# A change to a kernel

A Trainium2 kernel in raw Bass. Each change is traced through the code before it is run; then its result is given, and at the end why.

## The inputs

From the reference program:

~~~python
D_MODEL = 1024
BATCH = 1
SEQ = 256
DEPTH = 1
DEC_BATCH = 8
DEC_SEQ = 8
PAST_LEN = 2048
PAGE_SIZE = 128
SSD_INNER = 2 * D_MODEL
SSD_HEAD_DIM = 64
SSD_HEADS = SSD_INNER // SSD_HEAD_DIM
SSD_STATE = 128
SSD_GROUPS = 4
SSD_HPG = SSD_HEADS // SSD_GROUPS
CONV_K = 4
CONV_DIM = SSD_INNER + 2 * SSD_GROUPS * SSD_STATE
SSD_CHUNK = 128
GLA_HEADS = 4
GLA_KEY_DIM = D_MODEL // 2
GLA_VAL_DIM = D_MODEL
GLA_DK = GLA_KEY_DIM // GLA_HEADS
GLA_DV = GLA_VAL_DIM // GLA_HEADS
GLA_GATE_RANK = 16
GLA_TAU = 16.0
GLA_CHUNK = 64
N_EXPERTS = 16
N_EXPERT_GROUPS = 4
EXPERTS_PER_GROUP = N_EXPERTS // N_EXPERT_GROUPS
TOP_K = 2
EXPERT_FF = D_MODEL // 2
EPS = 1e-6
IN_SIZES = (SSD_INNER, CONV_DIM, SSD_HEADS, GLA_KEY_DIM, GLA_KEY_DIM, GLA_VAL_DIM, GLA_VAL_DIM,
            GLA_GATE_RANK, D_MODEL, D_MODEL)
IN_DIM = sum(IN_SIZES)
IN_OFFSETS = tuple(int(o) for o in np.cumsum(IN_SIZES)[:-1])
kernel_name = "hybrid_ssd_gla_moe_adaln_step"
~~~

The reference program's inputs, by name, type and shape:

~~~text
x_prompt: float32 [1, 256, 1024]
x_sample: float32 [8, 8, 1024]
c_prompt: float32 [1, 1024]
c_sample: float32 [8, 1024]
state_conv: float32 [1, 8, 3, 3072]
state_ssm: float32 [1, 8, 32, 64, 128]
state_gla: float32 [1, 8, 4, 128, 256]
w_ada: float32 [1, 1024, 6144]
b_ada: float32 [1, 6144]
norm1_w: float32 [1, 1024]
w_in: float32 [1, 1024, 10288]
conv_w: float32 [1, 4, 3072]
conv_b: float32 [1, 3072]
dt_bias: float32 [1, 32]
a_log: float32 [1, 32]
d_skip: float32 [1, 32]
ssd_norm_w: float32 [1, 2048]
w_ssd_br: float32 [1, 2048, 1024]
gla_gate_up: float32 [1, 16, 512]
gla_gate_b: float32 [1, 512]
gla_norm_w: float32 [1, 256]
w_gla_br: float32 [1, 1024, 1024]
merge_b: float32 [1, 2048]
w_out: float32 [1, 1024, 1024]
norm2_w: float32 [1, 1024]
w_router: float32 [1024, 16]
router_bias: float32 [16]
w_exp_gate: float32 [1, 16, 1024, 512]
w_exp_up: float32 [1, 16, 1024, 512]
w_exp_down: float32 [1, 16, 512, 1024]
final_norm_w: float32 [1024]
~~~

## The kernel

This version passes the check below. Parts that the changes do not touch are left out, as marked.

~~~python
from contextlib import ExitStack
import numpy as np
import concourse.bass as bass
from concourse import mybir
ALU = mybir.AluOpType
ACT = mybir.ActivationFunctionType
AX = mybir.AxisListType
F32 = mybir.dt.float32
U8 = mybir.dt.uint8
P = 128
D = 1024
KT = D // P
NP_, NS, ST = 256, 8, 8
NSAMP = NS * ST
T = NP_ + NSAMP
NSEQ = 1 + NS
QUAD = 32
HEADS, HD, NSTATE, GROUPS = 32, 64, 128, 4
PAIRS = HEADS // 2
PPG = PAIRS // GROUPS
GH, GDK, GDV = 4, 128, 256
RANK = 16
CONVK = 4
NX, NBC = 16, 8
NCONV = NX + NBC
E, EG, EPG = 16, 4, 4
# ... lines 27 to 32 stand in the diff
CH = 2048
# ... lines 34 to 42 left out
NV = V_DS + PAIRS
C_ONE = 0
C_EPS = C_ONE + P
C_QS = C_EPS + 1
C_ID = C_QS + NSEQ
# ... lines 48 to 51 left out
C_USD = C_US + P
# ... lines 53 to 59 stand in the diff
C_QE = C_YR + E
NC = C_QE + E
W_Z, W_X, W_B, W_C, W_DT, W_Q, W_K, W_V, W_R, W_GLR, W_GA, W_GB = (
    0, 2048, 4096, 4608, 5120, 5152, 5664, 6176, 7200, 8224, 8240, 9264)
def weight_order():
    def w_in(col, tiles):
# ... lines 66 to 90 left out
F_SLOT = [5, 9, 14, 18]
# ... lines 92 to 100 left out
def build(nc, d):
    ctx = ExitStack()
    with ctx:
        def sb(name, shape, dt=F32):
            return ctx.enter_context(nc.sbuf_tensor(name, shape, dt))
# ... lines 106 to 108 left out
        cst = sb("cst", [P, NC])
        lvw = sb("lvw", [P, len(MASKED) * T // 4], mybir.dt.int32)
        lvm = lvw[:, :].bitcast(U8).rearrange("p (l t) -> p l t", t=T)
        vec = sb("vec", [P, NV])
        hFw = sb("hF", [P, KT * T + 2 * ST])
        hF = hFw[:, 0:KT * T].rearrange("p (k t) -> p k t", t=T)
        regA = sb("regA", [P, 5632])
        qF = regA[:, 0:1280].rearrange("p (h t) -> p h t", t=T)
        kF = regA[:, 1280:2560].rearrange("p (h t) -> p h t", t=T)
        vT = regA[:, 2560:5632].rearrange("p (a c) -> p a c", a=3)
        zF = regA[:, 0:5120].rearrange("p (k t) -> p k t", t=T)
        oF = sb("oF", [P, KT, T])
# ... lines 121 to 123 left out
        xsFw = sb("xsF", [P, NX * T + 2 * ST + 512 + T])
        xsF = xsFw[:, 0:NX * T].rearrange("p (k t) -> p k t", t=T)
        bp = sb("bp", [P, 3 * 512 + 1280])
        bT = bp[:, 0:3 * 512].rearrange("p (a b) -> p a b", a=3)
        mod = sb("mod", [P, 48, NSEQ])
        modA = sb("modA", [P, KT, NSEQ])
        cF = sb("cF", [P, KT, NSEQ])
        scF = sb("scF", [P, KT, QUAD])
        rst = sb("rst", [P, T])
# ... lines 133 to 141 stand in the diff
        G = sb("G", [P, G_SIZE])
        adaS = sb("adaS", [P, 2, 256])
# ... lines 144 to 147 left out
            def take(self, *dims, part=P):
                n = int(np.prod(dims))
                a = self.region[0:part, self.at:self.at + n]
                self.at += n
                assert self.at <= self.width, (self.at, self.width)
                if len(dims) == 2:
                    a = a.rearrange("p (a b) -> p a b", a=dims[0])
                if len(dims) == 3:
                    a = a.rearrange("p (a b c) -> p a b c", a=dims[0], b=dims[1])
                return a
        gla = Carve(G, G_SIZE)
        gF = gla.take(GH, T)
        ebuf = gla.take(2, T)
        qk = gla.take(2, T)
        att = gla.take(2, T + P)
# ... lines 163 to 171 stand in the diff
        ext = gla.take(2, 348)
        cvo = gla.take(348)
        tmpx = Carve(xsF[:, :, :].rearrange("p k t -> p (k t)"), NX * T)
# ... lines 175 to 180 stand in the diff
        L = ssd.take(4, T).rearrange("p (b a) t -> p b a t", b=2)
# ... lines 182 to 206 left out
        moe.at = late.width
# ... lines 208 to 265 left out
        after = cst[:, C_R:C_R + P]
        ones = cst[:, C_ONE:C_ONE + P]
        reset = cst[:, C_RS:C_RS + T]
        upper_s = cst[:, C_US:C_US + P]
# ... lines 270 to 276 stand in the diff
        prio4 = cst[:, C_PR + 16:C_PR + 20]
        yrow = cst[:, C_YR:C_YR + E]
        eps = cst[:, C_EPS:C_EPS + 1]
# ... lines 280 to 287 left out
        s_ld0 = sem("s_ld0")
# ... lines 289 to 295 left out
        s_nsq = sem("s_nsq")
        s_nss = sem("s_nss")
        s_nsd = sem("s_nsd")
        s_nv = sem("s_nv")
        s_rst = sem("s_rst")
        s_ph = sem("s_ph")
        s_h = sem("s_h")
        s_hk = sem("s_hk")
        s_mp = sem("s_mp")
# ... lines 305 to 307 left out
        s_glrc = sem("s_glrc")
# ... lines 309 to 321 left out
        s_kdm = sem("s_kdm")
        s_kdt = sem("s_kdt")
        s_kdc = sem("s_kdc")
        s_o = sem("s_o")
        s_oc = sem("s_oc")
        s_gs = sem("s_gs")
        s_gsa = sem("s_gsa")
        s_gpf = sem("s_gpf")
        s_gpfc = sem("s_gpfc")
        s_sgi = sem("s_sgi")
        s_sgo = [sem("s_sgo0"), sem("s_sgo1")]
# ... lines 333 to 347 left out
        s_rd = sem("s_rd")
        s_ys = sem("s_ys")
# ... lines 350 to 381 left out
        s_x = sem("s_x")
# ... lines 383 to 407 left out
        s_hev = sem("s_hev")
# ... lines 409 to 431 left out
        def moe_chunk(eng, e, j, back=0):
# ... lines 433 to 447 left out
        def moe_used(eng, e, j, back=0):
# ... lines 449 to 461 left out
        class Chain:
            def __init__(self, eng, s, at=0):
                self.eng, self.s, self.n = eng, s, at
            def __call__(self, ins):
                ins.then_inc(self.s, 1)
                self.n += 1
            def wait(self):
                self.eng.wait_ge(self.s, self.n)
# ... lines 470 to 486 left out
        def _(sp):
# ... lines 488 to 491 left out
            def gla_in(hd):
                if hd:
# ... lines 494 to 508 stand in the diff
                    sp.wait_ge(s_gp, NL * GH)
                sp.dma_start(sn[:, q % 2], d["ss"][q]).then_inc(s_sin[q % 2], 16)
            def sums_in(q):
                if q >= 2:
# ... lines 513 to 523 stand in the diff
            def ssd_out(q):
                sp.wait_ge(s_sa, q + 1)
# ... lines 526 to 531 stand in the diff
            for s in range(N2 + LEAD):
# ... lines 533 to 537 left out
                if x == 26:
# ... lines 539 to 550 stand in the diff
                        gla_fin(hd)
# ... lines 552 to 645 left out
        def _(pe):
# ... lines 647 to 667 left out
            def ada_turn(c, out):
# ... lines 669 to 672 left out
                                   quads, start=True, stop=True)
# ... lines 674 to 682 stand in the diff
            pe.wait_ge(s_silc, 1)
            for c in range(8 + 3):
                if c < 8:
                    if c >= 2:
# ... lines 687 to 700 stand in the diff
            for hd in range(GH):
# ... lines 702 to 736 left out
            def kd_turn(hd):
                pe.wait_ge(s_kdm, 2 * hd + 1)
# ... lines 739 to 741 left out
                    pe.wait_ge(s_gpfc, hd)
# ... lines 743 to 755 stand in the diff
                    cols = slice(hd * GDV + v * P, hd * GDV + v * P + P)
                    o = b[2 + v]
                    pe.matmul(o[:, 0:P], vT[:, 0, cols], a[:, 0:P], start=True, stop=True)
# ... lines 759 to 779 stand in the diff
                mm.then_inc(s_gpf, 1)
# ... lines 781 to 793 left out
            def sums():
                pe.wait_ge(s_dtv, 4)
                pe.wait_ge(s_dtm, 1)
                pe.wait_ge(s_oc, 2 * GH)
# ... lines 798 to 802 left out
# ... lines 803 to 808 stand in the diff
# ... lines 809 to 822 left out
            def cb(g):
                if g == 0:
                    pe.wait_ge(s_slu, 2)
                    pe.wait_ge(s_oc, 2 * GH)
                else:
                    pe.wait_ge(s_sa, 4 * g - 2)
                for c0, win in windows(bcFw, g):
                    pe.matmul(b[3][c0:c0 + QUAD, NP_:T], win, bcF[:, 4 + g, NP_:T], start=True, stop=True,
                              tile_position=(0, c0))
                for c0, c1, rows in TT[:2]:
                    pe.matmul(b[3][:, c0:c1], bcF[:, g, c0:c1], bcF[:, 4 + g, c0:c1], start=True, stop=True)
# ... lines 834 to 847 stand in the diff
# ... lines 848 to 853 left out
                for hd in range(GH):
                    if s == F_SLOT[hd]:
                        kd_turn(hd)
# ... lines 857 to 865 stand in the diff
# ... lines 866 to 884 left out
            def x_turn(q):
# ... lines 886 to 893 left out
                for c0, win in windows(xsFw, q):
                    mm = pe.matmul(b[0][c0:c0 + QUAD, 2 * P:3 * P], win, ident, start=True, stop=True,
                                   tile_position=(0, c0))
                mm.then_inc(s_xt, 1)
            def state_read(q):
# ... lines 899 to 905 stand in the diff
# ... lines 906 to 911 left out
                mm.then_inc(s_rd, 1)
            x_turn(0)
            for q in range(PAIRS):
# ... lines 915 to 931 left out
                for t, (c0, c1, rows) in enumerate(TT):
# ... lines 933 to 939 stand in the diff
# ... lines 940 to 966 left out
            def tile(w, half, src, k0, first, last):
                for k in range(KT):
                    mm = pe.matmul(pj[half][:, 0:T], w[:, k, half * P:half * P + P], src[:, k0 + k, :],
                                   start=(first and k == 0), stop=(last and k == KT - 1), skip_group_check=True)
                mm.then_inc(s_used if half else s_first, 1)
# ... lines 972 to 1174 left out
        def level_of(j):
            hd, lv = divmod(j, NL)
            size = LEVELS[lv]
            return hd, lv, size, NP_ if size > ST else T
        def seqs(a):
            return a[:, NP_:T].rearrange("p (s t) -> p s t", t=ST)
# ... lines 1181 to 1189 stand in the diff
            act.wait_ge(s_set, 2)
            act.activation(scF[:, :, 0:NSEQ], cF[:, :, :], ACT.Silu).then_inc(s_silc, 1)
# ... lines 1192 to 1200 stand in the diff
                act.wait_ge(s_used, c + 1 if c < 8 else C_P2 + 2 * (c - 8) + 2)
                depth, dst = (2, adaS) if c >= 8 else (4, ada0)
                if c >= depth:
                    act.wait_ge(s_adt, c - depth + 1)
# ... lines 1205 to 1213 stand in the diff
                             (aex[:, :], d["a_log"].partition_broadcast(P)), (wr[:, :, 0:E], d["wr"]),
# ... lines 1215 to 1221 stand in the diff
                if g < 4:
                    act.activation(qF[:, g, :], src, ACT.Copy, scale=float(GDK) ** -0.5).then_inc(s_ev, 1)
                elif g < 8:
                    act.activation(kF[:, g - 4, :], src, ACT.Copy).then_inc(s_ev, 1)
# ... lines 1226 to 1266 left out
            for s in range(N2):
                for j in (2 * s, 2 * s + 1):
                    if j < NL * GH and j % NL:
                        hd, lv, size, n = level_of(j)
                        act.wait_ge(s_ge, 8 * hd + lv)
                        act.activation(ebuf[:, j % 2, 0:n], ebuf[:, j % 2, 0:n], ACT.Exp,
                                       scale=1.0 / TAU).then_inc(s_gexp, 1)
                if s in F_SLOT:
                    hd = F_SLOT.index(s)
                    act.wait_ge(s_kde, hd + 1)
                    act.activation(ekd, ekd, ACT.Exp, scale=1.0 / TAU).then_inc(s_kdx, 1)
                    if hd:
                        act.wait_ge(s_kdm, 2 * hd)
# ... lines 1280 to 1285 stand in the diff
                    if s == F_SLOT[hd] + 2:
# ... lines 1287 to 1293 stand in the diff
                        act.activation(gfin, b[4][:, 0:GDV], ACT.Copy).then_inc(s_gpfc, 1)
# ... lines 1295 to 1343 left out
            for q in range(PAIRS):
                before, afterwards = p3_tiles(q)
                if q + 1 < PAIRS:
# ... lines 1347 to 1353 stand in the diff
                    cols = slice(64 * j, 64 * j + 64)
                    act.activation(yS[:, q % 2, :, cols], b[1][:, 0:2 * P].rearrange("p (a c) -> p a c", a=2)[:, :, cols],
                                   ACT.Copy, scale=ecs[:, 2 * q + j:2 * q + j + 1]).then_inc(s_ys, 1)
# ... lines 1357 to 1359 left out
                act.activation(fin2[:, q % 2, :], b[0][:, 3 * P:4 * P], ACT.Copy).then_inc(s_pfc, 1)
# ... lines 1361 to 1380 left out
            for t in range(8):
                act.activation(rF[:, t, :], rF[:, t, :], ACT.Sigmoid,
                               bias=vec[:, V_MRG + t:V_MRG + 1 + t]).then_inc(s_sil, 1)
            for t in range(KT):
# ... lines 1385 to 1391 stand in the diff
            act.activation(combF, b[1][:, 0:T], ACT.Copy).then_inc(s_rqc, 1)
# ... lines 1393 to 1396 left out
            act.activation(scr[0:NSAMP, 2, :], b[0][0:NSAMP, 2 * E:3 * E], ACT.Sigmoid).then_inc(s_rta, 1)
# ... lines 1398 to 1473 left out
            for t, (c0, c1, rows) in enumerate(TT):
# ... lines 1475 to 1478 left out
                act.activation(ssq[0:rows, t:t + 1], ssq[0:rows, t:t + 1], ACT.Sqrt, bias=eps[0:rows, :],
                               scale=1.0 / D).then_inc(s_fsd, 1)
        @block.gpsimd
        def _(pool):
# ... lines 1483 to 1499 stand in the diff
            for s in range(N2 + 1):
# ... lines 1501 to 1513 left out
                if s in F_SLOT:
                    hd = F_SLOT.index(s)
                    if hd:
                        pool.wait_ge(s_kdt, hd)
                        pool.wait_ge(s_o, hd)
# ... lines 1519 to 1525 stand in the diff
                    if ct >= 2:
# ... lines 1527 to 1537 left out
                if s == 22:
                    pool.wait_ge(s_dtv, 4)
                    pool.tensor_tensor(dtm, dta[:, 2:3, :].to_broadcast([P, NS, HEADS]),
# ... lines 1541 to 1553 stand in the diff
                                       half_m.unsqueeze(2).to_broadcast([P, 2, HEADS]), ALU.mult).then_inc(s_dtm, 1)
# ... lines 1555 to 1557 left out
                hs = slice(2 * q, 2 * q + 2)
# ... lines 1559 to 1607 left out
        def masked_cb(dve, g):
            dve.wait_ge(s_cb, g + 1)
            o_ = cbm[:, g % 2, :]
            dve.tensor_tensor(o_[:, 0:NP_].rearrange("p (a c) -> p a c", a=2), b[3][:, 0:NP_].rearrange("p (a c) -> p a c", a=2),
                              upper.unsqueeze(1).to_broadcast([P, 2, P]), ALU.mult).then_inc(s_cbc, 1)
            dve.tensor_tensor(o_[:, NP_:T], b[3][:, NP_:T], upper_d, ALU.mult).then_inc(s_cbc, 1)
            dve.tensor_copy(o_[:, T:T + P], b[3][:, T:T + P]).then_inc(s_cbc, 1)
        @block.vector
# ... lines 1616 to 1621 stand in the diff
            for i in range(2):
# ... lines 1623 to 1634 stand in the diff
                nv.wait()
            def modulate(src):
# ... lines 1637 to 1650 stand in the diff
                                  ALU.add).then_inc(s_gxv, 1)
# ... lines 1652 to 1676 left out
            def merge(j):
# ... lines 1678 to 1694 left out
                m = lvm[:, MASKED.index(size), :]
                ins = dve.copy_predicated(a[:, 0:NP_], m[:, 0:NP_], bank[:, 0:NP_])
# ... lines 1697 to 1713 stand in the diff
                dst = bcF[:, ct, :] if ct < 8 else xsF[:, ct - 8, :]
                w = [vec[:, V_CW + i * NCONV + c:V_CW + i * NCONV + c + 1] for i in range(CONVK)]
# ... lines 1716 to 1734 left out
            for s in range(N2 + 1):
                for j in (2 * s - 2, 2 * s - 1):
                    if 0 <= j < NL * GH:
# ... lines 1738 to 1747 stand in the diff
                if s in F_SLOT:
                    hd = F_SLOT.index(s)
                    g_ = gF[:, hd, :]
                    if hd:
                        dve.wait_ge(s_kdm, 2 * hd)
                    dve.tensor_scalar(ekd[:, 0:NP_], g_[:, 0:NP_], g_[:, NP_ - 1:NP_], -1.0, ALU.subtract, ALU.mult)
                    dve.tensor_tensor(seqs(ekd), seqs(g_)[:, :, ST - 1:ST].to_broadcast([P, NS, ST]), seqs(g_),
                                      ALU.subtract).then_inc(s_kde, 1)
                for hd in range(GH):
# ... lines 1757 to 1769 stand in the diff
                    dve.wait_ge(s_dtp, 1)
                    dve.tensor_tensor(dtx[:, 0:2, :], b[0][:, 0:64].rearrange("p (a b) -> p a b", a=2),
                                      dtb[:, :].unsqueeze(1).to_broadcast([P, 2, HEADS]), ALU.add).then_inc(s_dtv, 1)
                    dve.tensor_tensor(dtx[:, 2, :], b[0][:, 64:96], dtb[:, :], ALU.add).then_inc(s_dtv, 1)
                if s == 22:
                    dve.wait_ge(s_dtv, 2)
                    dve.wait_ge(s_dta, 4)
                    dve.scalar_tensor_tensor(dtx, dtx, 0.0, dta, ALU.max, ALU.add).then_inc(s_dtv, 1)
# ... lines 1778 to 1780 left out
                if s == 23:
                    dve.wait_ge(s_cs, 1)
                    dve.tensor_copy(csT[:, 0:2, :], b[1][:, 0:64].rearrange("p (a b) -> p a b", a=2)).then_inc(s_dtv, 1)
# ... lines 1784 to 1790 stand in the diff
# ... lines 1791 to 1894 left out
            for t in range(8):
                dve.wait_ge(s_used if t % 2 else s_first, C_SSD + 2 * (t // 2) + 2)
                dve.wait_ge(s_sil, 6 + t)
# ... lines 1898 to 1904 stand in the diff
                            mod[:, 40:48, 1:].unsqueeze(3).to_broadcast([P, KT, NS, ST])).then_inc(s_gsx, 1)
            def residual(src, base, t, chain, tmp):
# ... lines 1907 to 1911 left out
                chain.wait()
# ... lines 1913 to 1916 left out
            mv.wait()
# ... lines 1918 to 1924 stand in the diff
                rt(ins)
                rt.wait()
# ... lines 1927 to 1986 left out
            with dve.If(few(dve)):
# ... lines 1988 to 1998 left out
                def one(e, v):
                    if not (isinstance(e, int) and e == 0):
                        turned(e, 1)
                    moe_used(dve, e, 3)
                    dve.wait_ge(s_esg, e + 1)
                    if not (isinstance(e, int) and e == 0):
                        dve.wait_ge(s_rd, PAIRS + e)
                    dve.tensor_tensor(actE, sgE, b[3][:, 0:WIDE], ALU.mult).then_inc(s_eac, 1)
                    if isinstance(e, int) and e == 0:
                        for t in range(1, XROWS // P):
                            copy_tokens(t)
                    else:
                        y_half(e, 1 - v, 1)
                def turned(e, back):
                    dve.wait_ge(s_rd, PAIRS + 1 - back + e)
                    if not (isinstance(e, int) and e == back):
                        moe_used(dve, e, 5, back + 1)
                    dve.tensor_copy(actT, b[4][:, 0:WIDE].rearrange("p (k c) -> p k c", k=BLOCKS)).then_inc(s_hev, 1)
# ... lines 2017 to 2059 left out
def constants():
# ... lines 2061 to 2078 left out
    c[:, C_USD:C_USD + NSAMP] = once[:, None] & (tok[:, None] // ST == s[None, :] // ST) & (tok[:, None] <= s[None, :])
    for j in range(2):
        mine = once & (tok // ST % 2 == j)
# ... lines 2082 to 2088 stand in the diff
    c[:, C_EPS] = EPS
    c[:, C_QE:C_QE + E] = i[:, None] % QUAD == np.arange(E)
# ... lines 2091 to 2098 left out
def kernel(**inputs):
# ... lines 2100 to 2107 left out
    w_in, ada = a["w_in"][0], cols(a["w_ada"][0])
    gla, out = cols(a["w_gla_br"][0]), cols(a["w_out"][0])
# ... lines 2110 to 2133 left out
    vec = np.concatenate([
# ... lines 2135 to 2137 left out
    cst, lvm = constants()
    arrays = {
# ... lines 2140 to 2147 stand in the diff
        "ss": a["state_ssm"][0].reshape(NS, PAIRS, P, NSTATE).transpose(1, 3, 0, 2),
# ... lines 2149 to 2166 left out
    sp = o["ssm_p"].transpose(0, 2, 1).reshape(1, 1, HEADS, HD, NSTATE)
# ... lines 2168 to 2170 left out
    return tuple(np.ascontiguousarray(v) for v in outs_)
~~~

## The check

Each version is built for the chip and then run in the instruction-level simulator with its race detector on. The run must end, and the outputs must be finite and agree with the reference within bounds. A version can fail by a data race, a semaphore race, a deadlock, NaN or inf, wrong values, a read of memory that it has not written, or a refusal by the build. The simulator fills memory that was never written with NaN and refuses most reads of bytes that still belong to an earlier tile.

## Change 1, to the kernel above

~~~diff
--- before.py
+++ after.py
@@ -27,6 +27,8 @@
 EPS = 1e-6
 TOP = 2
 CAP = 96
+ROUNDS = 2
+STEP_PAIRS = [0, 2, 1, 3]
 XROWS = TOP * T
 TAU = 16.0
 R = 6
@@ -53,7 +55,7 @@
 C_RSS = C_USD + NSAMP
 C_SEL = C_RSS + P
 C_SEQ = C_SEL + 2 * NSAMP
-C_SEQS = C_SEQ + NS
+C_SEQS = C_SEQ + ROUNDS * 2
 C_M2 = C_SEQS + NS
 C_PR = C_M2 + 2
 C_YR = C_PR + 16 + 4
@@ -133,9 +135,9 @@
         cvs = sb("cvs", [P, NCONV, NS * 3])
         ncv = sb("ncv", [P, NCONV, NSEQ * 3])
         wdt = sb("wdt", [P, KT, HEADS])
-        wgl = sb("wgl", [P, KT, RANK])
-        gup = xsFw[0:RANK, NX * T + 2 * ST:NX * T + 2 * ST + 512]
-        glr = xsFw[0:RANK, NX * T + 2 * ST + 512:]
+        wgl = sb("wgl", [P, KT, QUAD])
+        gup = xsFw[0:P, NX * T + 2 * ST:NX * T + 2 * ST + 512]
+        glr = xsFw[0:P, NX * T + 2 * ST + 512:]
         dtb = sb("dtb", [P, HEADS])
         aex = sb("aex", [P, HEADS])
         G_SIZE = 9900
@@ -163,9 +165,9 @@
         kd = gla.take(T)
         ekd = gla.take(T)
         eg = gla.take(NSAMP)
-        qg = gla.take(NSAMP)
+        qg = gla.take(NSAMP + 2 * ST)
         kdT = gla.take(2, P)
-        kdm = gla.take(NS, P)
+        vm = gla.take(ROUNDS, 2 * GDV)
         sgi = gla.take(NS, GDV)
         sgo = gla.take(2, 2, GDV)
         gfin = gla.take(GDV)
@@ -175,6 +177,9 @@
         gx = tmpx.take(GH, T)
         gax = tmpx.take(GH, T)
         vst = tmpx.take(2, T)
+        tmpx.at = 14 * T
+        oS = tmpx.take(2, GDV)
+        kds = tmpx.take(P)
         ssd = Carve(G, G_SIZE)
         sn = ssd.take(2, NS, P)
         so = ssd.take(2, NS, P)
@@ -270,7 +275,7 @@
         upper_d = cst[:, C_USD:C_USD + NSAMP]
         after_s = cst[:, C_RSS:C_RSS + P]
         pick = cst[:, C_SEL:C_SEL + 2 * NSAMP].rearrange("p (a t) -> p a t", a=2)
-        seqm = cst[0:NSAMP, C_SEQ:C_SEQ + NS]
+        seq4 = cst[0:NSAMP, C_SEQ:C_SEQ + ROUNDS * 2]
         seqs_m = cst[:, C_SEQS:C_SEQS + NS]
         half_m = cst[:, C_M2:C_M2 + 2]
         prio16 = cst[:, C_PR:C_PR + 16]
@@ -494,15 +499,16 @@
                     sp.wait_ge(s_o, hd)
                     sp.wait_ge(s_gsa, 8 * hd)
                 sp.dma_start(sgi, d["sg"][hd]).then_inc(s_sgi, 16)
-            def gla_out(hd, bp):
-                sp.wait_ge(s_gsa, 8 * hd + 2 * bp + 2)
-                sp.dma_start(d["sg_new"][hd, :, 2 * bp:2 * bp + 2], sgo[:, bp % 2]).then_inc(s_sgo[bp % 2], 16)
+            def gla_out(hd, n):
+                bp = STEP_PAIRS[n]
+                sp.wait_ge(s_gsa, 8 * hd + 2 * n + 2)
+                sp.dma_start(d["sg_new"][hd, :, 2 * bp:2 * bp + 2], sgo[:, n % 2]).then_inc(s_sgo[n % 2], 16)
             def gla_fin(hd):
                 sp.wait_ge(s_gpfc, hd + 1)
                 sp.dma_start(d["gla_p"][hd], gfin).then_inc(s_pst, 16)
             def ssd_in(q):
                 if q >= 2:
-                    sp.wait_ge(s_rd, q - 1)
+                    sp.wait_ge(s_rd, GH + q - 1)
                     sp.wait_ge(s_sm, q - 1)
                 else:
                     sp.wait_ge(s_onv, 13)
@@ -513,11 +519,11 @@
                     sp.wait_ge(s_y, q - 1)
                 else:
                     sp.wait_ge(s_csd, 16)
-                    sp.wait_ge(s_gs, 4 * GH)
+                    sp.wait_ge(s_gs, ROUNDS * GH)
                     sp.wait_ge(s_gsa, 8 * GH)
                     sp.wait_ge(s_gpf, GH)
                     sp.wait_ge(s_kdm, 2 * GH)
-                    sp.wait_ge(s_kdc, 2 * GH)
+                    sp.wait_ge(s_kdc, 3 * GH)
                 sp.dma_start(L[:, q % 2].rearrange("p a t -> p (a t)"),
                              d["csd"][2 * q:2 * q + 2].rearrange("a t -> (a t)").partition_broadcast(P)
                              ).then_inc(s_csb[q % 2], 16)
@@ -526,6 +532,8 @@
                 sp.dma_start(d["ss_new"][q], so[:, q % 2]).then_inc(s_sout[q % 2], 16)
                 sp.wait_ge(s_pfc, q + 1)
                 sp.dma_start(d["ssm_p"][q], fin2[:, q % 2]).then_inc(s_pf_out[q % 2], 16)
+            sp.dma_start(cst[:, 0:C_ID], d["cst"][:, 0:C_ID]).then_inc(s_x, 16)
+            sp.dma_start(oF[:, :, :], d["x"]).then_inc(s_x, 16)
             for i in range(C_P2):
                 load(i)
             gla_in(0)
@@ -539,12 +547,11 @@
                     sums_in(0)
                     sums_in(1)
                 for hd in range(GH):
-                    if x == F_SLOT[hd] + 2:
+                    if x == F_SLOT[hd] + 3:
                         gla_out(hd, 0)
-                    if x == F_SLOT[hd] + 3:
                         gla_out(hd, 1)
+                    if x == F_SLOT[hd] + 4:
                         gla_out(hd, 2)
-                    if x == F_SLOT[hd] + 4:
                         gla_out(hd, 3)
                         if hd + 1 < GH:
                             gla_in(hd + 1)
@@ -674,9 +681,7 @@
                 mm.then_inc(s_adt, 1)
             def norm_sums(n, src):
                 pe.wait_ge(s_nsq, n)
-                for k in range(KT):
-                    mm = pe.matmul(b[0][:, 0:T], ones, src[:, k, :], start=(k == 0), stop=(k == KT - 1))
-                mm.then_inc(s_nss, 1)
+                pe.matmul(b[0][:, 0:T], ones, src, start=True, stop=True).then_inc(s_nss, 1)
             def h_ready(n):
                 pe.wait_ge(s_h, n)
                 pe.wait_ge(s_mp, KT * n)
@@ -687,14 +692,16 @@
                         pe.wait_ge(s_adc, c - 1)
                     ada(c, b[2 + c % 2])
                 if c >= 3:
-                    pe.wait_ge(s_ld0, 16 * 3)
+                    pe.wait_ge(s_x, 16 * 2)
                     ada_turn(c - 3, b[5][:, 2 * NSEQ * (c - 3):2 * NSEQ * (c - 2)])
-                if c == 5:
-                    norm_sums(1, hF)
+                if c == 3:
+                    norm_sums(4, hF[:, 0, :])
             h_ready(1)
             pe.wait_ge(s_ld1, 16 * 2)
             for k in range(KT):
-                mm = pe.matmul(b[1][0:RANK, 0:T], wgl[:, k, :], hF[:, k, :], start=(k == 0), stop=(k == KT - 1))
+                q = k % 4 * QUAD
+                mm = pe.matmul(b[1][q:q + QUAD, 0:T], wgl[:, k, :], hF[:, k, :], start=(k < 4), stop=(k >= 4),
+                               tile_position=(0, q), skip_group_check=True)
             mm.then_inc(s_glr, 1)
             proj(0)
             pe.wait_ge(s_glrc, 1)
@@ -743,13 +750,21 @@
                 for t, (c0, c1, rows) in enumerate(TT):
                     mm = pe.transpose(b[4][0:rows, t * P:t * P + P], kd[:, c0:c1], ident)
                 mm.then_inc(s_kdt, 1)
+            def gla_read(hd):
+                pe.wait_ge(s_kdc, 3 * hd + 2)
+                pe.wait_ge(s_kdm, 2 * hd + 2)
+                pe.wait_ge(s_sgi, 16 * (hd + 1))
+                for c in range(4):
+                    mm = pe.matmul(b[4][QUAD * c:QUAD * c + QUAD, :], qg[:, 2 * ST * c:2 * ST * c + QUAD],
+                                   sgi[:, 2 * c:2 * c + 2, :].rearrange("p a c -> p (a c)"), start=True, stop=True,
+                                   tile_position=(0, QUAD * c))
+                mm.then_inc(s_rd, 1)
             def gla_o(hd):
                 a = att[:, hd % 2, :]
                 pe.wait_ge(s_gcp, NL * (hd + 1))
-                pe.wait_ge(s_kdm, 2 * hd + 2)
-                pe.wait_ge(s_sgi, 16 * (hd + 1))
                 if hd:
                     pe.wait_ge(s_oc, 2 * hd)
+                    pe.wait_ge(s_gsa, 8 * hd)
                 else:
                     pe.wait_ge(s_gxv, 4)
                 for v in range(2):
@@ -759,21 +774,25 @@
                     pe.matmul(o[:, P:2 * P], vT[:, 0, cols], a[:, 320:448], start=True, stop=False)
                     pe.matmul(o[:, P:2 * P], vT[:, 1, cols], a[:, P:2 * P], start=False, stop=True)
                     pe.matmul(o[:, NP_:T], vT[0:NSAMP, 2, cols], a[0:NSAMP, NP_:T], start=True, stop=True)
-                    for s in range(NS):
-                        mm = pe.matmul(o[:, NP_ + ST * s:NP_ + ST * s + ST], sgi[:, s, v * P:v * P + P],
-                                       qg[:, ST * s:ST * s + ST], start=False, stop=True,
-                                       skip_group_check=True)
+                pe.wait_ge(s_ys, hd + 1)
+                for v in range(2):
+                    for j in range(2):
+                        mm = pe.matmul(b[2 + v][:, NP_:T], oS[:, j, v * P:v * P + P], pick[:, j, :], start=False,
+                                       stop=True, skip_group_check=True)
                 mm.then_inc(s_o, 1)
-            def gla_state(hd, bp):
-                pe.wait_ge(s_kdc, 2 * hd + 2)
-                if bp:
-                    pe.wait_ge(s_gsa, 8 * hd + 2 * bp)
-                for j in range(2):
-                    mm = pe.matmul(b[4][:, j * GDV:(j + 1) * GDV], kdm[0:NSAMP, 2 * bp + j, :],
-                                   vT[0:NSAMP, 2, hd * GDV:(hd + 1) * GDV], start=True, stop=True)
+            def gla_state(hd, r):
+                pe.wait_ge(s_kdc, 3 * hd + 3)
+                pe.wait_ge(s_oc, 2 * hd + 2)
+                if r:
+                    pe.wait_ge(s_gsa, 8 * hd + 4)
+                for i in range(2):
+                    rows = slice(QUAD * i, QUAD * i + QUAD)
+                    mm = pe.matmul(b[2 + i], kds[rows, :], vm[rows, r, :], start=True, stop=True,
+                                   tile_position=(QUAD * i, 0))
                 mm.then_inc(s_gs, 1)
             def gla_prompt(hd):
-                pe.wait_ge(s_gsa, 8 * hd + 8)
+                pe.wait_ge(s_ys, hd + 1)
+                pe.wait_ge(s_kdc, 3 * hd + 1)
                 for t in range(2):
                     mm = pe.matmul(b[4][:, 0:GDV], kdT[:, t, :], vT[:, t, hd * GDV:(hd + 1) * GDV],
                                    start=(t == 0), stop=(t == 1))
@@ -803,6 +822,7 @@
                 pe.matmul(w[:, 160:192], ones, dta[:, 1, :], start=False, stop=True)
                 pe.matmul(w[:, 192:224], after_s, dta[:, 2, :], start=True, stop=True)
                 pe.matmul(w[:, 224:480], ones, dtm.rearrange("p a b -> p (a b)"), start=True, stop=True)
+                pe.wait_ge(s_gsa, 8 * GH)
                 pe.matmul(b[2][0:HEADS, 0:P], dta[:, 0, :], upper, start=True, stop=True)
                 pe.matmul(b[2][0:HEADS, P:2 * P], dta[:, 1, :], upper, start=True, stop=True)
                 pe.matmul(b[2][0:HEADS, NP_:T], dta[:, 2, :], upper_d, start=True, stop=True).then_inc(s_cs, 1)
@@ -834,14 +854,11 @@
                 pe.matmul(b[3][:, T:T + P], bcF[:, g, 0:P], bcF[:, 4 + g, P:2 * P],
                           start=True, stop=True).then_inc(s_cb, 1)
             for s in range(N2):
-                for hd in range(GH):
-                    if s == F_SLOT[hd] + 3:
-                        gla_state(hd, 2)
                 proj(16 + s)
                 for hd in range(GH):
+                    if s == F_SLOT[hd] + 1:
+                        gla_read(hd)
                     if s == F_SLOT[hd] + 2:
-                        gla_state(hd, 0)
-                    if s == F_SLOT[hd] + 4:
                         gla_prompt(hd)
                 if s % 2:
                     pe.wait_ge(s_mod, 1 + s // 2)
@@ -857,9 +874,9 @@
                     if s == F_SLOT[hd] + 1:
                         gla_o(hd)
                     if s == F_SLOT[hd] + 2:
+                        gla_state(hd, 0)
+                    if s == F_SLOT[hd] + 3:
                         gla_state(hd, 1)
-                    if s == F_SLOT[hd] + 3:
-                        gla_state(hd, 3)
                 if s == 20:
                     dt_proj()
                 if s == 22:
@@ -899,7 +916,7 @@
                 g = q // PPG
                 if q:
                     pe.wait_ge(s_sa, q)
-                    pe.wait_ge(s_ys, 2 * q)
+                    pe.wait_ge(s_ys, GH + 2 * q)
                 else:
                     pe.wait_ge(s_csa, 4)
                     pe.wait_ge(s_dtv, 6)
@@ -933,7 +950,7 @@
                     for j in range(2):
                         pe.matmul(b[4][64 * j:64 * j + 64, c0:c1], x_[:, t, 64 * j:64 * j + 64],
                                   L[:, q % 2, j, c0:c1], start=True, stop=True)
-                pe.wait_ge(s_ys, 2 * q + 2)
+                pe.wait_ge(s_ys, GH + 2 * q + 2)
                 for j in range(2):
                     pe.matmul(b[4][:, NP_:T], yS[:, q % 2, j, :], pick[:, j, :], start=False, stop=True,
                               skip_group_check=True)
@@ -1181,9 +1198,7 @@
         @block.scalar
         def _(act):
             act.dma_start(cF[:, :, :], d["c"]).then_inc(s_ldc, 16)
-            for dst, src in ((oF[:, :, :], "x"), (vec[:, :], "vec")):
-                act.dma_start(dst, d[src]).then_inc(s_ld0, 16)
-            act.dma_start(cst[:, 0:C_ID], d["cst"][:, 0:C_ID]).then_inc(s_ld0, 16)
+            act.dma_start(vec[:, :], d["vec"]).then_inc(s_ld0, 16)
             for dst, src in ((wgl[:, :, :], d["wgl"]), (gup[:, :], d["gup"])):
                 act.dma_start(dst, src).then_inc(s_ld1, 16)
             act.wait_ge(s_ldc, 16)
@@ -1192,9 +1207,9 @@
             def root(n):
                 act.wait_ge(s_nss, n)
                 act.activation(rst[:, :], b[0][:, 0:T], ACT.Sqrt, bias=eps, scale=1.0 / D).then_inc(s_nsd, 1)
-            def shift(n, base):
+            def shift(base):
                 for k in range(KT):
-                    act.wait_ge(s_hk, KT * (n - 1) + k + 1)
+                    act.wait_ge(s_hk, k + 1)
                     act.activation(hF[:, k, 0:NP_], hF[:, k, 0:NP_], ACT.Identity,
                                    bias=mod[:, base + k, 0:1]).then_inc(s_mp, 1)
             def ada_copy(c, src):
@@ -1205,9 +1220,13 @@
                 act.activation(dst[:, c % depth, :], src[:, 0:256], ACT.Copy).then_inc(s_adc, 1)
             for c in range(8):
                 ada_copy(c, b[2 + c % 2])
-                if c == 6:
+                if c == 3:
                     root(1)
-            shift(1, 0)
+            act.wait_ge(s_nv, 1)
+            act.wait_ge(s_rst, 2)
+            for k in range(KT // 2):
+                act.activation(hF[:, k, 0:NP_], oF[:, k, 0:NP_], ACT.Identity, bias=mod[:, k, 0:1],
+                               scale=modA[:, k, 0:1]).then_inc(s_mp, 1)
             act.dma_start(cst[:, C_ID:], d["cst"][:, C_ID:]).then_inc(s_ld3, 16)
             for dst, src in ((lvw[:, :], d["lvm"]), (cvs[:, :, :], d["cvs"]), (wdt[:, :, :], d["wdt"]),
                              (dtb[:, :], d["dt_bias"].partition_broadcast(P)),
@@ -1215,7 +1234,7 @@
                              (rb[:, :], d["router_bias"].partition_broadcast(P))):
                 act.dma_start(dst, src).then_inc(s_ld2, 16)
             act.wait_ge(s_glr, 1)
-            act.activation(glr[:, :], b[1][0:RANK, 0:T], ACT.Copy).then_inc(s_glrc, 1)
+            act.activation(glr[:, :], b[1][:, 0:T], ACT.Copy).then_inc(s_glrc, 1)
             def evac(g):
                 tile_done(act, g)
                 src = pj[g % 2][:, 0:T]
@@ -1280,6 +1299,12 @@
                         act.wait_ge(s_gsa, 8 * hd)
                     act.activation(eg, gF[:, hd, NP_:T], ACT.Exp, scale=1.0 / TAU).then_inc(s_kdx, 1)
                 evac(16 + s)
+                if s - 1 in F_SLOT:
+                    hd = F_SLOT.index(s - 1)
+                    act.wait_ge(s_rd, hd + 1)
+                    if hd:
+                        act.wait_ge(s_o, hd)
+                    act.activation(oS, b[4][:, :].rearrange("p (a c) -> p a c", a=2), ACT.Copy).then_inc(s_ys, 1)
                 if s % 2:
                     ada_copy(8 + s // 2, b[5])
                 for hd in range(GH):
@@ -1287,7 +1312,6 @@
                         act.wait_ge(s_o, hd + 1)
                         for v in range(2):
                             act.activation(oF[:, 2 * hd + v, :], b[2 + v][:, 0:T], ACT.Copy).then_inc(s_oc, 1)
-                    if s == F_SLOT[hd] + 4:
                         act.wait_ge(s_gpf, hd + 1)
                         if hd:
                             act.wait_ge(s_pst, 16 * hd)
@@ -1347,7 +1371,7 @@
                     sum_exp(q + 1)
                 for t in before:
                     evac(48 + t)
-                act.wait_ge(s_rd, q + 1)
+                act.wait_ge(s_rd, GH + q + 1)
                 if q >= 2:
                     act.wait_ge(s_y, q - 1)
                 for j in range(2):
@@ -1385,7 +1409,7 @@
                 act.wait_ge(s_mxv, 24 + 3 * t + 3)
                 act.activation(hF[:, t, :], x2[:, t, :], ACT.Square).then_inc(s_sq, 1)
             root(2)
-            shift(2, 24)
+            shift(24)
             act.wait_ge(s_set, 9)
             act.activation(spare, eps, ACT.Sigmoid)
             act.wait_ge(s_rtq, 1)
@@ -1483,17 +1507,19 @@
             def modulate(n, src, shift):
                 h_ = hF[:, :, NP_:T]
                 hs = h_.rearrange("p k (s t) -> p k s t", t=ST)
-                ph = Chain(pool, s_ph, 2 * (n - 1))
-                pool.wait_ge(s_rst, n)
+                ph = Chain(pool, s_ph, n - 1)
+                pool.wait_ge(s_rst, n + 1)
                 pool.wait_ge(s_nv, n)
-                ph(pool.tensor_tensor(h_, src[:, :, NP_:T], rst[:, NP_:T].unsqueeze(1).to_broadcast([P, KT, NSAMP]),
-                                      ALU.mult))
-                ph.wait()
-                ph(pool.tensor_tensor(hs, hs, modA[:, :, 1:].unsqueeze(3).to_broadcast([P, KT, NS, ST]), ALU.mult))
+                xs = src[:, :, NP_:T]
+                if n == 2:
+                    ph(pool.tensor_tensor(h_, xs, rst[:, NP_:T].unsqueeze(1).to_broadcast([P, KT, NSAMP]), ALU.mult))
+                    ph.wait()
+                    xs = h_
+                xs = xs.rearrange("p k (s t) -> p k s t", t=ST)
+                ph(pool.tensor_tensor(hs, xs, modA[:, :, 1:].unsqueeze(3).to_broadcast([P, KT, NS, ST]), ALU.mult))
                 ph.wait()
                 pool.tensor_tensor(hs, hs, mod[:, shift:shift + 8, 1:].unsqueeze(3).to_broadcast([P, KT, NS, ST]),
                                    ALU.add).then_inc(s_h, 1)
-            pool.wait_ge(s_ld0, 16 * 3)
             modulate(1, oF, 0)
             pool.wait_ge(s_ld3, 16)
             pool.wait_ge(s_ld2, 16 * 7)
@@ -1519,7 +1545,7 @@
                     pool.wait_ge(s_kdx, 2 * hd + 1)
                     pool.tensor_tensor(kd, kF[:, hd, :], ekd, ALU.mult).then_inc(s_kdm, 1)
                     pool.wait_ge(s_kdx, 2 * hd + 2)
-                    pool.tensor_tensor(qg, qF[:, hd, NP_:T], eg, ALU.mult).then_inc(s_kdm, 1)
+                    pool.tensor_tensor(qg[:, 0:NSAMP], qF[:, hd, NP_:T], eg, ALU.mult).then_inc(s_kdm, 1)
                 ct = s - 8
                 if 0 <= ct < NCONV:
                     c = chan(ct)
@@ -1541,13 +1567,13 @@
                                        seqs_m.unsqueeze(2).to_broadcast([P, NS, HEADS]), ALU.mult).then_inc(s_dtm, 1)
             for q in range(PAIRS):
                 if q == 0:
-                    pool.wait_ge(s_gs, 4 * GH)
+                    pool.wait_ge(s_gs, ROUNDS * GH)
                     pool.wait_ge(s_o, GH)
                     for i in range(2):
                         pool.wait_ge(s_sgo[i], 16 * 8)
                     pool.wait_ge(s_pst, 16 * GH)
                     pool.wait_ge(s_cvd, 5 * NCONV)
-                    pool.wait_ge(s_kdc, 2 * GH)
+                    pool.wait_ge(s_kdc, 3 * GH)
                     pool.wait_ge(s_gsa, 8 * GH)
                     pool.wait_ge(s_csa, 4)
                     pool.tensor_tensor(wm, wdec[:, 3:4, :].to_broadcast([P, 2, HEADS]),
@@ -1616,6 +1642,7 @@
         def _(dve):
             nv = Chain(dve, s_nv)
             st = Chain(dve, s_set)
+            dve.memset(qg[:, NSAMP:], 0.0)
             st(dve.memset(scF[:, :, :], 0.0))
             st(dve.memset(wr[:, :, :], 0.0))
             st(dve.memset(dtx, 0.0))
@@ -1623,12 +1650,10 @@
                 st(dve.memset(ext[:, i, 0:3], 0.0))
             for wide, n in ((hFw, KT * T), (bcFw, NBC * T), (xsFw, NX * T)):
                 st(dve.memset(wide[:, n:n + 2 * ST], 0.0))
-            def norm(n, src=None):
-                if src is not None:
-                    dve.tensor_tensor(hF[:, :, :], src, src, ALU.mult).then_inc(s_nsq, 1)
+            def norm(n, done):
                 dve.wait_ge(s_nsd, n)
                 dve.reciprocal(rst[:, :], rst[:, :]).then_inc(s_rst, 1)
-                dve.wait_ge(s_rst, n)
+                dve.wait_ge(s_rst, done)
             def scales(base, w):
                 nv(dve.scalar_tensor_tensor(modA[:, :, :], mod[:, base:base + 8, :], 1.0,
                                             vec[:, w:w + 8].unsqueeze(2).to_broadcast([P, KT, NSEQ]), ALU.add, ALU.mult))
@@ -1637,14 +1662,25 @@
                 for k in range(KT):
                     dve.scalar_tensor_tensor(hF[:, k, 0:NP_], src[:, k, 0:NP_], modA[:, k, 0:1], rst[:, 0:NP_],
                                              ALU.mult, ALU.mult).then_inc(s_hk, 1)
-            dve.wait_ge(s_ld0, 16 * 3)
-            norm(1, oF[:, :, :])
+            dve.wait_ge(s_x, 16 * 2)
+            sq = Chain(dve, s_nsq)
+            sq(dve.tensor_tensor(hF[:, :, :], oF[:, :, :], oF[:, :, :], ALU.mult))
+            for n in (4, 2, 1):
+                sq.wait()
+                sq(dve.tensor_tensor(hF[:, 0:n, :], hF[:, 0:n, :], hF[:, n:2 * n, :], ALU.add))
+            norm(1, 1)
+            dve.tensor_tensor(oF[:, :, :], oF[:, :, :], rst[:, :].unsqueeze(1).to_broadcast([P, KT, T]),
+                              ALU.mult).then_inc(s_rst, 1)
+            dve.wait_ge(s_ld0, 16)
             dve.wait_ge(s_adt, 8)
             dve.tensor_tensor(mod[:, 0:16, :], b[5][:, 0:16 * NSEQ].rearrange("p (a b) -> p a b", b=NSEQ),
                               vec[:, 0:16].unsqueeze(2).to_broadcast([P, 16, NSEQ]), ALU.add).then_inc(s_mod, 1)
             dve.wait_ge(s_mod, 1)
             scales(8, V_N1)
-            modulate(oF)
+            dve.wait_ge(s_rst, 2)
+            for k in range(KT // 2, KT):
+                dve.tensor_scalar(hF[:, k, 0:NP_], oF[:, k, 0:NP_], modA[:, k, 0:1], mod[:, k, 0:1],
+                                  ALU.mult, ALU.add).then_inc(s_mp, 1)
             for hd in range(GH):
                 dve.wait_ge(s_gate, hd + 1)
                 dve.tensor_scalar(gx[:, hd, :], b[2 + hd % 2][:, 0:T], vec[:, V_GB + hd:V_GB + hd + 1], None,
@@ -1697,17 +1733,17 @@
                 if size <= ST:
                     ins = dve.copy_predicated(a[0:NSAMP, NP_:T], m[0:NSAMP, NP_:T], bank[0:NSAMP, NP_:T])
                 ins.then_inc(s_gcp, 1)
-            def new_states(hd, bp):
-                dve.wait_ge(s_gs, 4 * hd + bp + 1)
+            def new_states(hd, r):
+                dve.wait_ge(s_gs, ROUNDS * hd + r + 1)
                 dve.wait_ge(s_sgi, 16 * (hd + 1))
                 dve.wait_ge(s_kdx, 2 * hd + 2)
-                n = 2 * hd + bp // 2
-                if n:
-                    dve.wait_ge(s_sgo[bp % 2], 16 * n)
-                for j in range(2):
-                    s = 2 * bp + j
-                    dve.scalar_tensor_tensor(sgo[:, bp % 2, j, :], sgi[:, s, :], eg[:, ST * s + ST - 1:ST * s + ST],
-                                             b[4][:, j * GDV:(j + 1) * GDV], ALU.mult, ALU.add).then_inc(s_gsa, 1)
+                for i in range(2):
+                    if 2 * hd + r:
+                        dve.wait_ge(s_sgo[i], 16 * (2 * hd + r))
+                    for j in range(2):
+                        s = 2 * STEP_PAIRS[2 * r + i] + j
+                        dve.scalar_tensor_tensor(sgo[:, i, j, :], sgi[:, s, :], eg[:, ST * s + ST - 1:ST * s + ST],
+                                                 b[2 + i][:, j * GDV:(j + 1) * GDV], ALU.mult, ALU.add).then_inc(s_gsa, 1)
             def conv(ct):
                 c = chan(ct)
                 row = ext[:, ct % 2, :]
@@ -1738,10 +1774,9 @@
                         merge(j)
                 for hd in range(GH):
                     if s == F_SLOT[hd] + 3:
+                        new_states(hd, 0)
+                    if s == F_SLOT[hd] + 4:
                         new_states(hd, 1)
-                        new_states(hd, 2)
-                    if s == F_SLOT[hd] + 4:
-                        new_states(hd, 3)
                 for j in (2 * s, 2 * s + 1):
                     if j < NL * GH:
                         exponents(j)
@@ -1757,13 +1792,14 @@
                     if s == F_SLOT[hd] + 1:
                         dve.wait_ge(s_kdt, hd + 1)
                         if hd:
-                            dve.wait_ge(s_gs, 4 * hd)
+                            dve.wait_ge(s_gs, ROUNDS * hd)
                             dve.wait_ge(s_gpf, hd)
                         dve.tensor_copy(kdT, b[4][:, 0:2 * P].rearrange("p (a b) -> p a b", a=2)).then_inc(s_kdc, 1)
-                        dve.tensor_tensor(kdm[0:NSAMP], b[4][0:NSAMP, 2 * P:3 * P].unsqueeze(1).to_broadcast([NSAMP, NS, P]),
-                                          seqm.unsqueeze(2).to_broadcast([NSAMP, NS, P]), ALU.mult).then_inc(s_kdc, 1)
-                    if s == F_SLOT[hd] + 2:
-                        new_states(hd, 0)
+                        dve.tensor_copy(kds[0:NSAMP, :], b[4][0:NSAMP, 2 * P:3 * P]).then_inc(s_kdc, 1)
+                        dve.tensor_tensor(vm[0:NSAMP].rearrange("p r (j c) -> p (r j) c", j=2),
+                                          vT[0:NSAMP, 2:3, hd * GDV:(hd + 1) * GDV].to_broadcast([NSAMP, 2 * ROUNDS, GDV]),
+                                          seq4.unsqueeze(2).to_broadcast([NSAMP, 2 * ROUNDS, GDV]),
+                                          ALU.mult).then_inc(s_kdc, 1)
                 if 0 <= s - 9 < NCONV:
                     conv(s - 9)
                 if s == 21:
@@ -1784,7 +1820,7 @@
                     dve.tensor_copy(csT[:, 2, :], b[1][:, 64:96]).then_inc(s_dtv, 1)
                 if s == 24:
                     dve.wait_ge(s_gpf, GH)
-                    dve.wait_ge(s_gs, 4 * GH)
+                    dve.wait_ge(s_gs, ROUNDS * GH)
                 if s in (26, 27):
                     for j in range(2):
                         hd = 2 * (s - 26) + j
@@ -1898,7 +1934,7 @@
                 mv(dve.tensor_tensor(rF[:, t, :], rF[:, t, :], pj[t % 2][:, 0:T], ALU.mult))
                 mv.wait()
                 mv(dve.tensor_tensor(gbF[:, t, :], gbF[:, t, :], rF[:, t, :], ALU.add))
-            dve.wait_ge(s_x, 16)
+            dve.wait_ge(s_x, 16 * 3)
             dve.wait_ge(s_mod, 17)
             scales(32, V_N2)
             dve.tensor_copy(gsx.rearrange("p k (s t) -> p k s t", t=ST),
@@ -1918,7 +1954,7 @@
             dve.memset(os_, 0.0)
             dve.memset(xsFw[:, NX * T:NX * T + CAP], 0.0)
             st(dve.memset(scr, 0.5))
-            norm(2)
+            norm(2, 3)
             modulate(x2)
             rt = Chain(dve, s_rtv)
             def step(ins):
@@ -2082,7 +2118,7 @@
         c[:, C_M2 + j] = mine
         c[:, C_SEL + j * NSAMP:C_SEL + (j + 1) * NSAMP] = mine[:, None] & (tok[:, None] == s[None, :])
     c[:, C_SEQS:C_SEQS + NS] = once[:, None] & (tok[:, None] // ST == np.arange(NS)[None, :])
-    c[:NSAMP, C_SEQ:C_SEQ + NS] = (s[:, None] // ST) == np.arange(NS)[None, :]
+    c[:NSAMP, C_SEQ:C_SEQ + ROUNDS * 2] = s[:, None] // ST % 4 == np.arange(ROUNDS * 2)[None, :]
     c[:, C_PR:C_PR + 16] = 16 - np.arange(16)
     c[:, C_PR + 16:C_PR + 20] = 4 - np.arange(4)
     c[:, C_YR:C_YR + E] = CAP * np.arange(E)
@@ -2140,8 +2176,8 @@
         "w": w, "x": fmajor(x), "c": fmajor(c), "vec": vec, "cst": cst, "lvm": lvm,
         "cvs": fmajor(a["state_conv"][0].reshape(NS * 3, -1)),
         "wdt": w_in[:, W_DT:W_DT + HEADS].reshape(KT, P, HEADS).transpose(1, 0, 2),
-        "wgl": w_in[:, W_GLR:W_GLR + RANK].reshape(KT, P, RANK).transpose(1, 0, 2),
-        "gup": a["gla_gate_up"][0],
+        "wgl": np.pad(w_in[:, W_GLR:W_GLR + RANK], ((0, 0), (0, QUAD - RANK))).reshape(KT, P, QUAD).transpose(1, 0, 2),
+        "gup": np.tile(np.pad(a["gla_gate_up"][0], ((0, QUAD - RANK), (0, 0))), (4, 1)),
         "dt_bias": a["dt_bias"][0], "a_log": a["a_log"][0], "router_bias": a["router_bias"],
         "wr": a["w_router"].reshape(KT, P, E).transpose(1, 0, 2),
         "sg": a["state_gla"][0].transpose(1, 2, 0, 3),
~~~

### Trace

1. The diff, hunk by hunk.
 - Constants: `ROUNDS = 2`, `STEP_PAIRS`; the `C_SEQ` block goes from 8 columns to 4; `seqm` becomes `seq4`.
 - `wgl` to 32 columns; `gup` and `glr` to 128 rows; host padding and tiling to match.
 - G carve: `qg` gains 16 columns, `kdm` becomes `vm`; `oS` and `kds` lie in xsF tiles 14 and 15.
 - SP: `gla_out` order, counts on `s_rd`, `s_gs`, `s_kdc`; `cst` and `x` loads move to `s_x`.
 - PE: one-matmul `norm_sums` (b[0]), `glr` in four column tiles (b[1]), new `gla_read` (b[4], `s_rd`), `gla_o`, `gla_state` on b[2] and b[3], `gla_prompt`, SSD waits on `s_ys`.
 - ACT: `oS` copy with `s_ys`, half of the first modulate, `s_rd` wait at `GH + q + 1`.
 - Pool: `modulate` chain, `qg[:, 0:NSAMP]`, new counts.
 - DVE: `qg` memset, square tree, in-place `oF`, `new_states(hd, r)`, `kds`, `vm`, `norm(2, 3)`, `s_x` at 48.

2. Does the carve fit? 1280+640+640+896+320+320+64+80+256+1024+2048+1024+256+696+348 = 9892, against `G_SIZE = 9900`. For tmpx, 14*320 = 4480, +512 +128 = 5120 = NX*T. Both assertions hold. `conv` writes `xsF[:, 14]` at s = 31, long after the last `kds` read at s = 21, and DVE has waited `s_gs` at s = 24.

3. First norm. The square and three adds give `s_nsq` = 4, which is what `norm_sums(4, ...)` waits for. The reciprocal gives `s_rst` = 1 and the `oF` product gives 2. ACT waits 2 and Pool waits `n + 1` = 2. ACT adds 4 to `s_mp` and DVE 4, so `h_ready(1)` sees 8. In the second norm the reciprocal gives 3, matching `norm(2, 3)`. Pool's chain starts at 0, then at 1, and each wait equals its own count. Pool loses its `s_ld0` wait, but `s_nv` 1 comes from DVE after `dve.wait_ge(s_ld0, 16)`. ACT's `eps` is covered by PE's `s_x` wait of 32 ahead of `s_nss`. Closed.

4. Low-rank gate. k = 0..3 start the four quadrants and k = 4..7 accumulate. The Trainium skill's PSUM page says that first_mm clears bank by quadrant, so the quadrants are independent. Tiled `gup` sums the partials and padded rows are zero. Values hold.

5. State algebra. Quadrant i of `kds` holds sequences 4i..4i+3; `vm` column 2r+j keeps sequence 4i+2r+j, so the pair is 2i+r. `STEP_PAIRS[2r+i]` gives 0, 2, 1, 3 for (r,i) = (0,0), (0,1), (1,0), (1,1). Equal. `gla_out` n waits `8*hd + 2*n + 2`, which is 2, 4, 6, 8 for head 0, against two increments per (r,i). Equal. The two row tiles write different banks.

6. Read algebra. `gla_read` c = 3 reads `qg[:, 48:80]`; columns 64..79 come from `dve.memset(qg[:, NSAMP:], 0.0)`, which precedes the DVE `s_kdc` increments PE waits for. `pick` keeps one row per token, so `oS` adds correctly to `b[2 + v][:, NP_:T]`.

7. Can `gla_read` at s = F+1 deadlock? It waits `s_kdc` 3hd+2, from DVE step F+1 after `merge(2s-2)`. The level issue on PE is left out. In the passing code `gla_state(hd, 2)` stood before `proj` at F+3 and needed DVE step F+3, also behind `merge(2s-2)`, for head 0 with j = 14 and 15. Those levels were therefore issued a PE step earlier, so the new wait can be met. ACT copies `oS` after `evac(16 + s)` and PE passes `gla_read` before that step's ada work, so no cycle forms there.

8. Bank 4 in a head: transposes, DVE copies (`s_kdc` 3hd+2), `gla_read`, ACT copy (`s_ys` hd+1), `gla_prompt`, ACT `gfin` (`s_gpfc`), next `kd_turn`. Each is awaited. Banks 2 and 3: `gla_state` waits `s_oc` 2hd+2, the next `gla_o` waits `s_gsa` 8hd, and `sums` waits `s_gsa` 32. Whether `cb(0)` follows `sums` stands in left-out lines.

9. Is `vT` ready for DVE's new read? DVE has passed `s_kdt`, behind PE, Pool's `s_kdm` and ACT's `s_kdx`. An earlier ACT copy is covered by that chain and a DVE copy by its own queue.

10. `s_rd` is the shared counter to finish. `gla_read` adds `mm.then_inc(s_rd, 1)` four times. The SSD users move: `sp.wait_ge(s_rd, GH + q - 1)` and `act.wait_ge(s_rd, GH + q + 1)`. For q = 15 ACT waits 20, the new total after 16 state reads. Are there later users? DVE's expert code has `dve.wait_ge(s_rd, PAIRS + e)` in `one` and `dve.wait_ge(s_rd, PAIRS + 1 - back + e)` in `turned`. Neither is in the diff. Their base of PAIRS = 16 was exact before, so the counter was not cleared between phases and expert e's turn brought it to 17 + e.

11. First trip that waits: `one(1, v)` calls `turned(1, 1)`, which waits 16 + 1 - 1 + 1 = 17, meant to be expert 0's transposes. The counter is already 20 after the SSD phase, so the wait passes at once. `moe_used` is skipped because e == back. The next instruction is `dve.tensor_copy(actT, b[4][:, 0:WIDE]...)`. PE's turn of expert 0 into b[4] can start only after `s_eac` from `one(0)`, so nothing now orders its write before this read.

12. The next wait in `one(1, v)`, `PAIRS + e` = 17, also passes early, ahead of DVE's overwrite of `actE`. For e = 2, 3 and 4 the thresholds 18, 19 and 20 are also below or at 20; after that each wait is four turns early. The PSUM page says that a TensorE write and a VectorE read of one bank and quadrant at once raise `PSUM_COLLISION` and return wrong data.

13. Could this be a semaphore race? All `s_rd` increments are from PE in program order, so the value is well defined but the threshold is stale. The symptom is the unordered pair of accesses. It cannot hang, since every wait is looser.

14. `s_ys` also gains four; its printed users are corrected and any others stand in left-out lines. `pe.matmul(b[2 + i], ...)` passes a bank unsliced, and what `b` holds is left out, so a build refusal is a small remaining possibility.

15. Weighing: the attention rewrite closes on values, slots and counts. The certain fault is the expert phase's `s_rd` thresholds, left at base PAIRS while the counter starts four higher. The forecast is a data race, first on b[4] between PE's transposes for expert 0 and DVE's copy to `actT`, then on `actE`.

Verdict before the run: it fails with a data race (chance of passing: 5 in 100).

### Result

The version failed with a data race.

~~~text
PsumBankConflict: PSUM bank conflict (core 0): DVE READ(bank4) and the earlier PE WRITE(bank4) both use PSUM bank 7, partitions 0-31, and nothing orders them: the earlier instruction is PE instruction #2125 and engine DVE is only synchronized with PE instructions through #2122.
Prior Instruction I-3628 :  PE Matmult out=[dt.float32@bank4_set+256:[[512, 128], [1, 128]]] in=[dt.float32@cst_set+138:[[1356, 128], [1, 128]], dt.float32@oF_set+2176:[[2560, 128], [1, 128]]] start_tensor_calc=True stop_tensor_calc=True is_transpose=True tile_size=(128, 128) tile_position=(0, 0)  update:S[s_rd]++1
Current Instruction I-8678 : DVE TensorCopy wait:S[s_rd]>=17 out=[dt.float32@hF_set+1536:[[2576, 128], [1, 384]]] in=[dt.float32@bank4_set:[[512, 128], [1, 384]]]  update:S[s_hev]++1
~~~

## Trying a fix

Steps 10 to 12 found this. The current DVE TensorCopy carries `S[s_rd]>=17` and reads `bank4`; the prior PE Matmult, #2125, carries `S[s_rd]++1`, while DVE is synchronized only through #2122. Both printed waits, in `turned` and `one`, need `GH` added.

~~~diff
--- before.py
+++ after.py
@@ -2039,5 +2039,5 @@
                     dve.wait_ge(s_esg, e + 1)
                     if not (isinstance(e, int) and e == 0):
-                        dve.wait_ge(s_rd, PAIRS + e)
+                        dve.wait_ge(s_rd, GH + PAIRS + e)
                     dve.tensor_tensor(actE, sgE, b[3][:, 0:WIDE], ALU.mult).then_inc(s_eac, 1)
                     if isinstance(e, int) and e == 0:
@@ -2047,5 +2047,5 @@
                         y_half(e, 1 - v, 1)
                 def turned(e, back):
-                    dve.wait_ge(s_rd, PAIRS + 1 - back + e)
+                    dve.wait_ge(s_rd, GH + PAIRS + 1 - back + e)
                     if not (isinstance(e, int) and e == back):
                         moe_used(dve, e, 5, back + 1)
~~~

After the SSD phase `s_rd` stands at 20, and expert 0's transposes bring it to 21, which is now what both waits ask for when e is 1; each later expert adds one. The copy to `actT` and the overwrite of `actE` then follow PE. No space or count elsewhere moves. What remains is a left-out wait on `s_rd` or `s_ys` with the old base, or a later fault that this race hid. Passing is likely. Chance of passing: 85 in 100.

The patched version passed the check.

The run confirms that the two raised thresholds cure the reported race; the patched version was not run on a chip. The patch restores the order that the base of 16 gave before, adds none beyond it, and gives up no part of the change. The try says that both waits need `GH`. In `one` the wait stands behind `turned(e, 1)`, which under the patch has already waited for the same count on the same queue, so the raise in `turned` alone restores the order. Neither hunk was run alone. That expert 0's turn and each later one add exactly one to `s_rd` rests on left-out PE lines; the message prints one such increment. The forecast's 21 at e = 1 holds in `turned` for `back` = 1.

## Why change 1 failed

A wait for at least a count that earlier increments already meet does not order what follows it behind a later increment. Unless something else gives that order, the threshold must also count the increments made before the one it means. That follows from `wait_ge` and the four `mm.then_inc(s_rd, 1)` of `gla_read`. Before the change the same lines were protected because `s_rd` held exactly `PAIRS` when the expert phase began.

The fault is real on a chip: the copy can read `b[4]` before or during the transposes.

The trace in hindsight. Steps 10 and 11 decided it: 4 + 16 = 20 against a first threshold of 17. Recounted and correct: 9892 of 9900, `s_nsq` = 4, `s_rst` = 3, the `STEP_PAIRS` map, thresholds 18, 19 and 20.

Step 9 closes on "a DVE copy by its own queue". That reason is not enough by itself: the Trainium skill's VectorE page says that same-engine order does not make a read-after-write safe without a semaphore or an intervening DVE op. The writer of `vT` is left out, but PE waits `s_vcp` for its copies in `kd_turn(0)`, ahead of the `s_kdt` that DVE has passed, so the step's conclusion holds.

Step 11's "can start only after `s_eac`" and step 7's level order also rest on left-out PE lines. Step 11 names `turned(1, 1)`; the message fits it.

The pass of the patched version, with the two `s_rd` waits changed and nothing else, settles under the checker step 14's doubts on `s_ys` and `b[2 + i]`, and step 8's on `cb(0)`. Step 12's early pass ahead of the `actE` overwrite is closed too, though no run reported it. Whether that overwrite was a race rests on left-out lines, since `moe_used(dve, e, 3)` and the wait on `s_esg` stand before it.

To carry over. When a change adds increments to a semaphore that later phases count from a fixed base, list every wait on it, including those outside the diff, and raise each by the number of added increments that come before the one it means.
